# A change to a kernel

A Trainium2 kernel in raw Bass. Each change is traced through the code before it is run; then its result is given, and at the end why.

## The inputs

From the reference program:

~~~python
D_MODEL = 1024
BATCH = 1
SEQ = 256
DEPTH = 4
CHUNK = 64
Q_BLOCK = 128
N_MIXERS = 3
N_FOX = (DEPTH + 2) // 3
N_GLA = (DEPTH + 1) // 3
N_HGRN = DEPTH // 3
EPS = 1e-6
FOX_HEADS = 16
FOX_HEAD_DIM = D_MODEL // FOX_HEADS
FOX_IN = 4 * D_MODEL + FOX_HEADS
GLA_HEADS = 4
GLA_DK = D_MODEL // 2 // GLA_HEADS
GLA_DV = D_MODEL // GLA_HEADS
GLA_RANK = 16
GLA_TAU = 16.0
GLA_IN = 2 * GLA_HEADS * GLA_DK + 2 * D_MODEL + GLA_RANK
HGRN_EXPAND = 128
HGRN_HEADS = D_MODEL // HGRN_EXPAND
HGRN_DV = D_MODEL // HGRN_HEADS
HGRN_IN = 4 * D_MODEL
PEER_HEADS = 8
PEER_NKEYS = 128
PEER_EXPERTS = PEER_NKEYS * PEER_NKEYS
PEER_DQ = 256
PEER_TOPK = 16
PEER_TOKEN_BLOCK = 128
kernel_name = "hybrid_fox_gla_hgrn2_peer_trunk"
_drawn_inputs = setup_inputs
def setup_inputs(seed: int = 0) -> dict:
    key = jax.random.key(seed)
    ks = jax.random.split(key, 24)
    nrm = jax.random.normal
    D = D_MODEL
    f32 = jnp.float32
    return {
        "x": nrm(ks[0], (BATCH, SEQ, D), f32),
        "norm_mix": 1.0 + 0.05 * nrm(ks[1], (DEPTH, D), f32),
        "norm_ffn": 1.0 + 0.05 * nrm(ks[2], (DEPTH, D), f32),
        "fox_w_in": nrm(ks[3], (N_FOX, D, FOX_IN), f32) * D ** -0.5,
        "fox_b_f": 2.0 + 0.5 * nrm(ks[4], (N_FOX, FOX_HEADS), f32),
        "fox_q_gain": 1.0 + 0.05 * nrm(ks[5], (N_FOX, FOX_HEAD_DIM), f32),
        "fox_k_gain": 1.0 + 0.05 * nrm(ks[6], (N_FOX, FOX_HEAD_DIM), f32),
        "fox_w_out": nrm(ks[7], (N_FOX, D, D), f32) * D ** -0.5,
        "gla_w_in": nrm(ks[8], (N_GLA, D, GLA_IN), f32) * D ** -0.5,
        "gla_w_up": nrm(ks[9], (N_GLA, GLA_RANK, GLA_HEADS * GLA_DK), f32) * GLA_RANK ** -0.5,
        "gla_b_alpha": 0.1 * nrm(ks[10], (N_GLA, GLA_HEADS * GLA_DK), f32),
        "gla_out_gain": 1.0 + 0.05 * nrm(ks[11], (N_GLA, GLA_HEADS, GLA_DV), f32),
        "gla_w_out": nrm(ks[12], (N_GLA, D, D), f32) * D ** -0.5,
        "hgrn_w_in": nrm(ks[13], (N_HGRN, D, HGRN_IN), f32) * D ** -0.5,
        "hgrn_lb_logits": 0.5 * nrm(ks[14], (DEPTH, D), f32),
        "hgrn_out_gain": 1.0 + 0.05 * nrm(ks[15], (N_HGRN, HGRN_HEADS, HGRN_DV), f32),
        "hgrn_w_out": nrm(ks[16], (N_HGRN, D, D), f32) * D ** -0.5,
        "peer_w_q": nrm(ks[17], (DEPTH, D, PEER_HEADS * PEER_DQ), f32) * D ** -0.5,
        "peer_sub_keys": nrm(ks[18], (DEPTH, PEER_HEADS, 2, PEER_NKEYS, PEER_DQ // 2), f32) * (PEER_DQ // 2) ** -0.5,
        "peer_u": nrm(ks[19], (DEPTH, PEER_EXPERTS, D), f32) * D ** -0.5,
        "peer_v": nrm(ks[20], (DEPTH, PEER_EXPERTS, D), f32) * (PEER_HEADS * PEER_TOPK) ** -0.5,
    }
def setup_inputs(seed=0):
    import zlib
    import numpy as np
    out = dict(_drawn_inputs(seed))
    spreads = {}
    factors = {'fox_k_gain': 2.739}
    for name, (base, spread) in spreads.items():
        noise = np.random.default_rng([zlib.crc32(name.encode()), seed]).standard_normal(out[name].shape)
        drawn = base * np.exp(spread * noise) if base else spread * noise
        out[name] = __import__('jax').numpy.asarray(drawn.astype(out[name].dtype))
    for name, factor in factors.items():
        out[name] = (out[name] * factor).astype(out[name].dtype)
    return out
~~~

## The kernel

This version passes the check below. Parts that the changes do not touch are left out, as marked.

~~~python
from contextlib import ExitStack
import numpy as np
import concourse.bass as bass
from concourse import mybir
ALU = mybir.AluOpType
ACT = mybir.ActivationFunctionType
F32 = mybir.dt.float32
F32R = mybir.dt.float32r
U32 = mybir.dt.uint32
BF16 = mybir.dt.bfloat16
F16 = mybir.dt.float16
AX = mybir.AxisListType
P = 128
D = 1024
SEQ = 256
TT = SEQ // P
DC = D // P
DEPTH = 4
EPS = 1e-6
NEG = -1e30
FOX_HEADS, FOX_DH = 16, 64
GLA_HEADS, GLA_DK, GLA_RANK, GLA_TAU = 4, 128, 16, 16.0
HGRN_HEADS = 8
PH, NK, TOPK = 8, 128, 16
GATE_SCALE = 2.0 ** 14
NCH = NK
HALF = NCH // 2
LEVELS = 7
TB = 16
GB = SEQ // TB
GL = 2 * GB + 2
RAW, HI, LO = 4, 4, 2
EARLY = range(6)
LATE = range(6, DC)
# ... lines 35 to 40 stand in the diff
PICKS_AT = 60
CAND_BLOCKS = ((0, 2, 16, 0), (2, 5, 8, 32), (5, 16, 2, 56))
NCAND = 78
U_BANKS = (2, 3, 4, 5)
QUERY_BANKS = (4, 5, 7)
SUMMED = 2 * PH - 2
KIND = ["fox", "gla", "hgrn", "fox"]
GROUPS = {"fox": 4, "gla": 3, "hgrn": 4}
SMALL = {"fox": 1, "gla": 1, "hgrn": 0}
POWERS = {"fox": 5, "gla": 4, "hgrn": 4}
HEADS = {"fox": FOX_HEADS, "gla": GLA_HEADS, "hgrn": HGRN_HEADS}
HANDED = [(0, 0), (1, 1), (2, 2), (4, 4)]
BANKS = (4, 0)
class Plan:
    def __init__(self):
        self.layers = []
        n = ev = tq = gu = fox = pw = 0
        for l, kind in enumerate(KIND):
            L = {"l": l, "kind": kind, "ev": ev, "tq": tq, "gu": gu, "fox": fox, "lin": l - fox, "pw": pw}
            L["small"] = n
            n += SMALL[kind]
            L["in"] = n
            n += GROUPS[kind] * DC
            L["out"] = n
            n += DC
            L["wq"] = n
            n += 2 * PH
            L["u"] = n
            n += NCH
            L["v"] = n
            n += NCH
            L["end"] = n
            ev += 4 * (GROUPS[kind] - (kind == "fox"))
            tq += 2 if kind == "gla" else 4
            if kind == "fox":
                fox += 1
            else:
                L["masks"] = [(L["out"] + 1 + tt) % HI for tt in range(TT)]
                gu += 2 * HEADS[kind]
            pw += POWERS[kind]
            self.layers.append(L)
        self.slabs = n
# ... lines 83 to 88 left out
for _name, _w in (("mix", DEPTH * DC), ("ffn", DEPTH * DC), ("gla_gain", DC), ("hgrn_gain", DC),
                  ("qg", 2), ("kg", 2), ("bf", 2), ("lb", DEPTH * DC)):
# ... lines 91 to 116 left out
def build(nc, stream, x, prm_d, wup_d, sk_d, out):
    N = PLAN.slabs
    with ExitStack() as ctx:
# ... lines 120 to 124 left out
        xx = sb("xx", [P, DC, 2, SEQ], F32R)
        xhi, xlo = xx[:, :, 0, :], xx[:, :, 1, :]
# ... lines 127 to 148 left out
        ps = ctx.enter_context(nc.psum_tensor("ps", [P, 8, 512], F32))
        s_raw = [sem(f"s_raw{i}") for i in range(RAW)]
        s_hi, s_lo, s_used = sem("s_hi"), sem("s_lo"), sem("s_used")
        s_x, s_prm, s_const = [sem(f"s_x{tt}") for tt in range(TT)], sem("s_prm"), sem("s_const")
        s_tp, s_xhi, s_xlo = sem("s_tp"), sem("s_xhi"), sem("s_xlo")
        s_dg, s_rr, s_xt, s_nhi, s_nlo = sem("s_dg"), sem("s_rr"), sem("s_xt"), sem("s_nhi"), sem("s_nlo")
        s_fin, s_res, s_ssa, s_ss, s_sq = (sem(n) for n in ("s_fin", "s_res", "s_ssa", "s_ss", "s_sq"))
# ... lines 156 to 244 left out
            with eng.Fori(lo4, hi4) as i:
                for s in range(4):
                    body(i, s, i * 4 + s)
            for s in range(4):
                body(hi4, s, 4 * hi4 + s)
        def log_gate(L, h, tt=None):
            return xx[:, h] if tt is None else xx[:, h, :, tt * P:(tt + 1) * P]
        def early_heads(L):
            return HEADS[L["kind"]] * len(EARLY) // DC
        def chunk(j):
            return H[:, j, :] if isinstance(j, int) else H[:, bass.ds(j, 1), :].rearrange("p c t -> p (c t)")
        @block.sync
        def _(sp):
            for tt in range(TT):
                sp.dma_start(resid[:, tt, :], x[tt * P:(tt + 1) * P, :]).then_inc(s_x[tt], 16)
            for s in range(RAW):
                sp.dma_start(raw[:, s, :], stream[s]).then_inc(s_raw[s], 16)
            def load(n, s):
                sp.wait_ge(s_lo, n - RAW + 1)
                sp.dma_start(raw[:, s, :], stream[bass.ds(n, 1)].rearrange("o p c -> p (o c)")
                             if not isinstance(n, int) else stream[n]).then_inc(s_raw[s], 16)
            def load_run(a, b):
                lo4 = -(-a // RAW)
                for n in range(a, min(lo4 * RAW, b)):
                    load(n, n % RAW)
                hi4 = b // RAW
                if hi4 > lo4:
                    with sp.Fori(lo4, hi4) as i:
                        for s in range(RAW):
                            load(i * RAW + s, s)
                for n in range(max(lo4, hi4) * RAW, b):
                    load(n, n % RAW)
            def load_half_columns(n0):
                for j in range(DC):
                    n, nh, c = n0 + j, j // 4, 2 * (j % 4)
                    sp.wait_ge(s_lo, n - RAW + 1)
                    sp.dma_start(raw[:, n % RAW, :].rearrange("p (c w) -> p c w", c=2),
                                 stream[n0 + c:n0 + c + 2, :, nh * 512:(nh + 1) * 512].rearrange("c p w -> p c w")
                                 ).then_inc(s_raw[n % RAW], 16)
            at = RAW
            for n0 in SPLIT_GATES:
                load_run(at, n0)
# ... lines 287 to 295 stand in the diff
        def _(pool):
            chain = [0]
            def link(ins):
                chain[0] += 1
                ins.then_inc(s_pc, 1)
                pool.wait_ge(s_pc, chain[0])
            pool.dma_start(prm[:], prm_d).then_inc(s_prm, 16)
            link(nc.gpsimd.memset(ident[:], 0.0))
            nc.gpsimd.affine_select(out=ident[:], in_=ident[:], compare_op=ALU.not_equal, fill=1.0,
                                    base=0, pattern=[[-1, P]], channel_multiplier=1).then_inc(s_const, 1)
            pool.wait_ge(s_const, 1)
            link(nc.gpsimd.memset(minus_half, -0.5))
            link(nc.gpsimd.memset(ones[:], 1.0))
            link(nc.gpsimd.tensor_copy(identb[:], ident[:]))
            link(nc.gpsimd.memset(BIG0, -1.0))
            link(nc.gpsimd.affine_select(out=BIG0[:, 0:P], in_=BIG0[:, 0:P], compare_op=ALU.is_ge, fill=0.0,
                                         base=0, pattern=[[1, P]], channel_multiplier=-1))
            link(nc.gpsimd.tensor_copy(nur[:], BIG0[:, 0:P]))
            link(nc.gpsimd.iota(BIG0[:, P:P + 2 * TOPK], pattern=[[1, TOPK], [0, 2]], base=0, channel_multiplier=0,
                                allow_small_or_imprecise_dtypes=True))
            link(nc.gpsimd.tensor_copy(iap[:].rearrange("p a b -> p (a b)"), BIG0[:, P:P + 2 * TOPK]))
            link(nc.gpsimd.iota(BIG0[:, 0:P], pattern=[[1, P]], base=0, channel_multiplier=0,
                                allow_small_or_imprecise_dtypes=True))
            link(nc.gpsimd.tensor_copy(iota16[:], BIG0[:, 0:P]))
            link(nc.gpsimd.memset(maskb[:], 0.0))
            link(nc.gpsimd.affine_select(out=maskb[:], in_=maskb[:], compare_op=ALU.is_ge, fill=NEG,
                                         base=0, pattern=[[-1, P]], channel_multiplier=1))
            nc.gpsimd.memset(sm[:, 59:60], 0.0).then_inc(s_const, 1)
            def keep(ap, pattern, base, cm):
                link(nc.gpsimd.affine_select(out=ap, in_=ap, compare_op=ALU.is_ge, fill=0.0,
                                             base=base, pattern=pattern, channel_multiplier=cm))
            norms = [0]
            def norm_power(out_, in_):
                norms[0] += 1
                pool.wait_ge(s_ss, norms[0])
                nc.gpsimd.tensor_tensor(out_, in_, minus_half.broadcast_to([P, in_.shape[1]]), ALU.pow).then_inc(s_sq, 1)
            def split_first(n0):
                for n in (n0, n0 + 1):
                    if n:
                        pool.wait_ge(s_lo, n)
                    pool.wait_ge(s_hi, n + 1)
                    if n >= LO:
                        pool.wait_ge(s_used, n - LO + 1)
                    nc.gpsimd.tensor_tensor(lo[:, n % LO, :], raw[:, n % RAW, :], hi[:, n % HI, :],
                                            ALU.subtract).then_inc(s_lo, 1)
            def fox_constants(L):
                qg = PRM["qg"] + L["fox"]
                if L["l"] == 0:
                    pool.wait_ge(s_prm, 16)
                    link(nc.gpsimd.tensor_tensor(esel[:], ident[:, 0:FOX_HEADS], ident[:, 32:32 + FOX_HEADS], ALU.add))
# ... lines 346 to 374 left out
            for L in PLAN.layers:
# ... lines 376 to 394 left out
                else:
                    for tt in range(TT):
                        pool.wait_ge(s_used, L["out"] - 2 + tt)
# ... lines 398 to 405 left out
        def _(act):
# ... lines 407 to 411 left out
            def round_slab(n, base):
                k = base % RAW
                act.wait_ge(s_raw[k], landed(n, base))
                if not (isinstance(n, int) and n < HI):
                    act.wait_ge(s_used, n - HI + 1)
                nc.scalar.copy(hi[:, base % HI, :], raw[:, k, :]).then_inc(s_hi, 1)
            def landed(n, base):
                return 16 * (n // RAW + 1) if isinstance(n, int) else (n + (RAW - base % RAW)) * (16 // RAW)
            def transposed(tau, gain, chunks=range(DC)):
                for c in chunks:
                    act.wait_ge(s_tp, DC * tau + (c | 1) + 1)
                    nc.scalar.activation(xhi[:, c, :], ps[:, c // 2, (c % 2) * SEQ:(c % 2 + 1) * SEQ], ACT.Copy,
                                         scale=1.0 if gain is None else prm[:, gain + c:gain + c + 1]
                                         ).then_inc(s_xhi, 1)
            def squares(r):
                act.wait_ge(s_res, 4 * r + 4)
# ... lines 428 to 431 left out
            def evacuate(L, g):
# ... lines 433 to 437 left out
                act.wait_ge(s_used, L["in"] + DC * (g + 1))
                if g == 0:
                    act.wait_ge(s_sq, L["pw"] + 1)
                for tt in (1, 0) if L["kind"] == "fox" and g == 2 else (0, 1):
                    for nh in range(2):
                        nc.scalar.activation(PR[:, tt, g * D + nh * 512:g * D + (nh + 1) * 512],
                                             ps[:, BANKS[g % 2] + 2 * tt + nh, :], fn,
                                             scale=MIX_SCALE[:, tt:tt + 1]).then_inc(s_ev, 1)
            def project_in(L):
                G = GROUPS[L["kind"]]
                for n in range(L["small"] + 2, L["out"] + 1):
# ... lines 449 to 451 left out
                    g, k = divmod(n - L["in"] - 2, DC)
# ... lines 453 to 461 left out
            def rounded_log_gate(L, h):
                act.wait_ge(s_used, L["in"] + (GROUPS[L["kind"]] - 1) * DC + h + 1)
# ... lines 464 to 579 left out
            for L in PLAN.layers:
# ... lines 581 to 604 left out
                for c in range(2 * PH):
# ... lines 606 to 608 left out
                    if c < SUMMED:
                        act.wait_ge(s_used, L["wq"] + c + 1)
                        nc.scalar.copy(QT[:, c, :], ps[:, QUERY_BANKS[c % 3], SEQ:2 * SEQ]).then_inc(s_qc, 1)
                act.wait_ge(s_used, L["wq"] + 2 * PH)
                nc.scalar.copy(QT[:, SUMMED:2 * PH, :].rearrange("p c t -> p (c t)"),
                               ps[:, QUERY_BANKS[SUMMED % 3], :]).then_inc(s_cev, 1)
                n0 = L["u"]
                for q in range(4):
                    act.wait_ge(s_xt, DC * l + 2 * q + 2)
                    nc.scalar.copy(xhi[:, 2 * q:2 * q + 2, :], XT[:, 2 * q:2 * q + 2, :]).then_inc(s_nhi, 1)
                def u_pair(i, s):
                    act.wait_ge(s_used, i * 4 + (L["u"] + s + 1))
                    nc.scalar.activation(H[:, bass.ds(i * 4 + (s - 1), 2), :].rearrange("p c t -> p (c t)"),
                                         ps[:, 4 + s // 2, :], ACT.Gelu).then_inc(s_cev, 1)
                def u_steps(j0, j1):
                    with act.Fori(j0 // 4, j1 // 4) as i:
                        for s in range(4):
                            round_slab(i * 4 + (n0 + s + 2), n0 + s + 2)
# ... lines 627 to 640 left out
                def corrections(i, b):
                    act.wait_ge(s_used, i * 4 + (L["u"] + 2 * b + 2))
# ... lines 643 to 647 left out
                def sum_step(i, s, first=False):
                    round_slab(i * 4 + (n0 + s + 2), n0 + s + 2)
# ... lines 650 to 664 left out
                n0 = L["v"]
                def round_w(j, s, wait=True):
                    if wait:
                        act.wait_ge(s_used, j + (n0 - 3))
                    nc.scalar.copy(xhi[:, s, :], chunk(j)).then_inc(s_whi, 1)
                for half in range(2):
                    j0 = half * HALF
                    act.wait_ge(s_hm, GL * l + 2 + (half + 1) * GB)
                    for s in range(2):
                        if half == 0:
                            act.wait_ge(s_xfree, 2 * l + s + 1)
                        round_w(j0 + s, s, wait=half == 1)
                    if half == 0:
                        gelu_sums(NCH // 4 - 1, 0)
                        corrections(NCH // 4 - 1, 1)
                    def v_step(i, s, k):
                        n = k + (n0 + j0 + 2)
                        if not isinstance(i, int) or n < N:
                            round_slab(n, n0 + s + 2)
                        if not isinstance(i, int) or i == 0 or s < 2:
                            round_w(k + (j0 + 2), (s + 2) % 4, wait=not (isinstance(i, int) and half == 0 and k < 2))
                        if half == 0 and isinstance(i, int) and i == 0 and s == 0:
                            gelu_sums(NCH // 4 - 1, 1)
                    steps(act, HALF, v_step, first=True)
        @block.vector
        def _(dve):
            chain = [0]
            def mark(ins):
                chain[0] += 1
                ins.then_inc(s_dve, 1)
            def join():
                dve.wait_ge(s_dve, chain[0])
            def link(ins):
                mark(ins)
                join()
            def split_slab(n, base):
                dve.wait_ge(s_hi, n + 1)
                if not (isinstance(n, int) and n < LO):
                    dve.wait_ge(s_used, n - LO + 1)
                nc.vector.tensor_tensor(lo[:, base % LO, :], raw[:, base % RAW, :], hi[:, base % HI, :],
                                        ALU.subtract).then_inc(s_lo, 1)
            def transposed(tau, gain, chunks=range(DC)):
                for c in chunks:
                    dve.wait_ge(s_xhi, DC * tau + (c | 1) + 1)
                    nc.vector.scalar_tensor_tensor(
                        out=xlo[:, c, :], in0=ps[:, c // 2, (c % 2) * SEQ:(c % 2 + 1) * SEQ],
                        scalar=1.0 if gain is None else prm[:, gain + c:gain + c + 1], in1=xhi[:, c, :],
                        op0=ALU.mult, op1=ALU.subtract).then_inc(s_xlo, 1)
            def mean_squares(out_, in_, n):
                nc.vector.tensor_scalar(out_, in_, 1.0 / n, EPS, ALU.mult, ALU.add).then_inc(s_ss, 1)
# ... lines 715 to 728 stand in the diff
            def scale_diagonals(stage):
                dve.wait_ge(s_sq, ab["rows"])
                scale = {"mix": MIX_SCALE, "ffn": FFN_SCALE}[stage]
                for tt in range(TT):
                    ins = nc.vector.tensor_scalar(DG[stage][:, tt, :], ident[:], scale[:, tt:tt + 1], None, ALU.mult)
                ins.then_inc(s_dg, 1)
                ab["rr"] += 1
            def scale_rows(stage, bank):
                dve.wait_ge(s_rr, ab["rr"])
                link(nc.vector.tensor_copy(RB[stage], ps[:, bank, 0:SEQ]))
            def scaled_chunk(l, c):
                gain = PRM["ffn"] + DC * l + c
                nc.vector.scalar_tensor_tensor(
                    out=XT[:, c, :], in0=ps[:, c // 2, (c % 2) * SEQ:(c % 2 + 1) * SEQ],
                    scalar=prm[:, gain:gain + 1], in1=RB["ffn"], op0=ALU.mult, op1=ALU.mult).then_inc(s_xt, 1)
            def query_sum(l, c):
                dve.wait_ge(s_qc, SUMMED * l + c + 1)
                nc.vector.tensor_tensor(QT[:, c, :], ps[:, QUERY_BANKS[c % 3], 0:SEQ], QT[:, c, :],
                                        ALU.add).then_inc(s_qs, 1)
            def scaled_low(l, q):
                dve.wait_ge(s_nhi, 4 * l + q + 1)
                w = slice(2 * q, 2 * q + 2)
                nc.vector.tensor_tensor(xlo[:, w, :], XT[:, w, :], xhi[:, w, :], ALU.subtract).then_inc(s_nlo, 1)
            def forget_gates(L):
                bias = prm[0:FOX_HEADS, PRM["bf"] + L["fox"]:PRM["bf"] + L["fox"] + 1]
                dve.wait_ge(s_used, L["small"] + 1)
                scale_rows("mix", 1)
                link(nc.vector.tensor_tensor(LFT[0:16, :], ps[0:16, 0, 0:SEQ], RB["mix"][0:16, :], ALU.mult))
                link(nc.vector.tensor_scalar(LFT[0:16, :], LFT[0:16, :], bias, None, ALU.add))
                nc.vector.scalar_tensor_tensor(out=LFA[0:16, :], in0=LFT[0:16, :], scalar=-1.0, in1=LFT[0:16, :],
                                               op0=ALU.mult, op1=ALU.min).then_inc(s_da, 1)
                ab["da"] += 1
            def log_forget(L):
                ab["ab"] += 1
                dve.wait_ge(s_ab, ab["ab"])
                nc.vector.scalar_tensor_tensor(out=LFB[0:16, :], in0=LFT[0:16, :], scalar=0.0, in1=LFA[0:16, :],
                                               op0=ALU.min, op1=ALU.subtract).then_inc(s_lf, 1)
            def norm_qk(L, k):
                f = L["fox"]
                def square(side, tt):
                    dve.wait_ge(s_ev, L["ev"] + 4 * (side + 1))
                    v = PR[:, tt, side * D:(side + 1) * D]
                    mark(nc.vector.tensor_tensor(SCR[:, tt * D:(tt + 1) * D], v, v, ALU.mult))
                def head_sums(side, tt):
                    join()
                    mark(nc.vector.tensor_reduce(
                        QS[:, 32 * side + 16 * tt:32 * side + 16 * tt + 16],
                        SCR[:, tt * D:(tt + 1) * D].rearrange("p (h d) -> p h d", d=FOX_DH), AX.X, ALU.add))
# ... lines 777 to 810 left out
            def fox_core(L):
# ... lines 812 to 820 left out
                sig = lambda half: PR[:, :, 3 * D + half * 512:3 * D + (half + 1) * 512]
                def gate_out_of_psum(half):
                    dve.wait_ge(s_used, gate_slab + 4 * (half + 1))
                    for tt in range(TT):
                        nc.vector.tensor_scalar(sig(half)[:, tt, :], ps[:, 6 + tt, :], MIX_SCALE[:, tt:tt + 1],
                                                -87.0 if half == 0 else None, ALU.mult,
                                                *((ALU.max,) if half == 0 else ())).then_inc(s_fg, 1)
                def one_plus():
                    dve.wait_ge(s_fe, 2 * f + 1)
                    mark(nc.vector.tensor_scalar(sig(0), sig(0), 1.0, None, ALU.add))
# ... lines 831 to 875 left out
            def gla_gates(L, k):
                lg = LG[:, :, 0:512]
                if k == 4:
                    dve.wait_ge(s_used, L["small"] + 1)
# ... lines 880 to 898 left out
            def bound_logits():
                lb = prm[:, PRM["lb"]:PRM["lb"] + DEPTH * DC].rearrange("p (r c) -> p r c", c=DC)
                e, m = LBC[:, 0:32].rearrange("p (r c) -> p r c", c=DC), LBC[:, 32:40]
                link(nc.vector.tensor_reduce(m, lb.rearrange("p r c -> p c r"), AX.X, ALU.max))
                nc.vector.tensor_tensor(e, lb, m.unsqueeze(1).broadcast_to([P, DEPTH, DC]),
                                        ALU.subtract).then_inc(s_lbd, 1)
            def hgrn_bounds():
# ... lines 906 to 910 left out
                link(nc.vector.tensor_reduce(r, e.rearrange("p r c -> p c r"), AX.X, ALU.add))
                link(nc.vector.reciprocal(r, r))
                link(nc.vector.tensor_tensor(e, e, r.unsqueeze(1).broadcast_to([P, DEPTH, DC]), ALU.mult))
                link(nc.vector.tensor_copy(m, e[:, 0, :]))
                for j in range(1, i + 1):
                    link(nc.vector.tensor_tensor(m, m, e[:, j, :], ALU.add))
                nc.vector.tensor_tensor(lbs[:], m, e[:, 0, :], ALU.subtract).then_inc(s_lb, 1)
            def hgrn_bound_rows():
                dve.wait_ge(s_lbr, 1)
                nc.vector.tensor_copy(LBR.rearrange("p (b c) -> p b c", b=2), ps[:, 0:2, :]).then_inc(s_lbc, 1)
                nc.vector.tensor_scalar(OML.rearrange("p (b c) -> p b c", b=2), ps[:, 0:2, :], -1.0, 1.0,
                                        ALU.mult, ALU.add).then_inc(s_lbc, 1)
                dve.wait_ge(s_lbc, 2)
            def hgrn_gates(L, k):
# ... lines 925 to 930 left out
                if k in (22, 23):
                    tt = k - 22
                    join()
                    nc.vector.tensor_tensor(SCR2[:, tt, :], SCR2[:, tt, :], LBR, ALU.add).then_inc(s_da, 1)
                    ab["da"] += 1
                if k in (24, 25):
                    tt = k - 24
                    dve.wait_ge(s_da, ab["da"])
                    nc.vector.tensor_scalar(PR[:, tt, D:2 * D], SCR2[:, tt, :], -1.0, 1.0,
                                            ALU.mult, ALU.add).then_inc(s_hk, 1)
# ... lines 941 to 944 left out
            def linear_core(L):
# ... lines 946 to 966 left out
                for u in range(U + 1):
# ... lines 968 to 992 left out
                    if u >= 1:
# ... lines 994 to 996 left out
                        half = ps[:, 2 + 2 * (w % 2):4 + 2 * (w % 2), :].rearrange("p b (l t) -> p b l t", t=P)
# ... lines 998 to 1003 left out
                        nc.vector.copy_predicated(slots, picked[:, 0:4, :], half[:, 0]).then_inc(s_gm, 1)
                        dve.wait_ge(s_gs, g + 1)
                        dve.wait_ge(s_gm, g + 1)
                        ins = nc.vector.copy_predicated(slots, picked[:, 4:8, :], half[:, 1])
                        if kind == "gla":
                            link(ins)
                            ins = nc.vector.tensor_tensor(SS[:, w % 2], slots[:, 0:2, :], slots[:, 2:4, :], ALU.add)
# ... lines 1011 to 1038 left out
            def route(L, tt, spend):
# ... lines 1040 to 1052 left out
                for a0, a1, nb, at in CAND_BLOCKS:
                    na = a1 - a0
                    ins = nc.vector.tensor_tensor(
                        ch[:, :, at:at + na * nb].rearrange("p h (a b) -> p h a b", b=nb),
                        v[:, :, 0, a0:a1].unsqueeze(3).broadcast_to([P, PH, na, nb]),
                        v[:, :, 1, 0:nb].unsqueeze(2).broadcast_to([P, PH, na, nb]), ALU.add)
# ... lines 1059 to 1072 left out
                link(nc.vector.tensor_tensor(rows[:, 0, :], rows[:, 0, :], rows[:, 1, :], ALU.add))
                link(nc.vector.scalar_tensor_tensor(out=pos, in0=rows[:, 0, :], scalar=-416.0, in1=pos,
                                                    op0=ALU.add, op1=ALU.add))
# ... lines 1076 to 1090 left out
                for side in range(2):
# ... lines 1092 to 1101 left out
                    for w in (1024, 512, 256):
                        link(nc.vector.tensor_tensor(EQH[:, 0:w], EQH[:, 0:w], EQH[:, w:2 * w], ALU.add))
                        spend(70 + w // 2)
                    k2 = EQH[:, 0:256].rearrange("p (a k h) -> p a k h", a=2, h=PH)
                    link(nc.vector.tensor_tensor(ROUT[tt][:, side, :].rearrange("p (h k) -> p k h", k=TOPK),
                                                 k2[:, 0], k2[:, 1], ALU.add))
                    spend(210)
            def gate(L, tt):
                l, EX = L["l"], EXS[tt]
                dve.wait_ge(s_gn, TT * l + tt + 1)
                link(nc.vector.tensor_reduce(ZS[:, 8:16], EX, AX.X, ALU.add))
# ... lines 1113 to 1117 left out
            def split_w(k, n, s):
                dve.wait_ge(s_whi, n)
                nc.vector.tensor_tensor(xlo[:, s, :], chunk(k), xhi[:, s, :], ALU.subtract).then_inc(s_wlo, 1)
# ... lines 1121 to 1124 left out
            def key_one_hots(i, half, at):
                dve.wait_ge(s_g, i + (at + 2))
                nc.vector.tensor_tensor(ohg[:, 1].rearrange("p t (a b) -> p t a b", b=2),
                                        pairs(iota16[:, half * HALF:(half + 1) * HALF], HALF),
# ... lines 1129 to 1138 left out
            def weigh(i, half, at):
                dve.wait_ge(s_g, i + (at + 3))
                v = H[:, half * HALF:(half + 1) * HALF, bass.ds(i * TB, TB)]
# ... lines 1142 to 1145 left out
            for tt in range(TT):
                dve.wait_ge(s_x[tt], 16)
                nc.vector.memset(sm[:, 60 + tt:61 + tt], 0.0).then_inc(s_res, 2)
            dve.wait_ge(s_prm, 16)
            dve.wait_ge(s_const, 2)
            for L in PLAN.layers:
# ... lines 1152 to 1191 left out
                residual(2 * l + 1, L["wq"], FOX_BANKS if kind == "fox" else ROW_BANKS)
# ... lines 1193 to 1238 left out
                feed()
                row_one_hots(0)
                gated(0, 2 * GB * l)
                while fed[0] <= L["u"] + HALF:
                    feed()
                for half in range(2):
                    n0 = (L["u"] + HALF, L["v"])[half]
                    at, eq = g0 + half * GB, 2 * GB * l + half * GB
                    if half == 1:
                        split_w(0, NCH * l + 1, 0)
                    def sums(n, b):
                        dve.wait_ge(s_uc, n)
                        w = H[:, NCH - 4 + b:NCH - 2 + b, :]
                        nc.vector.tensor_tensor(w, ps[:, U_BANKS[b]:U_BANKS[b] + 2, 0:SEQ], w, ALU.add).then_inc(s_uh, 1)
                    def g_step(i, s, k):
                        first, last = isinstance(k, int) and k < 4, isinstance(k, int) and k >= HALF - 4
                        following = (0, 1, at + GB, eq + GB) if last else (i + 1, half, at, eq)
                        more = not (half == 1 and last)
                        split_slab(k + (n0 + 1), n0 + s + 1)
                        if half == 0 and (s == 2 or s == 0 and not first):
                            sums(i * 2 + (HALF // 2 * l + s // 2), 2 - s)
                        if half == 1 and first and s == 0:
                            sums(HALF // 2 * (l + 1), 2)
                        if half == 1 and not (isinstance(k, int) and k == HALF - 1):
                            split_w(k + 1, k + (NCH * l + 2), (s + 1) % 4)
                        if s == 1:
                            if first:
                                dve.wait_ge(s_cev, (1 + HALF) * l + 1 + HALF // 2 * (half + 1))
                            weigh(i, half, at)
                        if more and s == 1:
                            key_one_hots(*following[:3])
                        if more and s == 2:
                            row_one_hots(following[0])
                        if more and s == 3:
                            gated(following[0], following[3])
                    steps(dve, HALF, g_step, first=True)
                n0 = L["v"] + HALF
                dve.wait_ge(s_wlo, NCH * l + HALF)
                split_w(HALF, NCH * l + HALF + 1, 0)
                def v_step(i, s, k):
                    if not (isinstance(k, int) and k == HALF - 1):
# ... lines 1280 to 1286 stand in the diff
                nc.tensor.matmul(out_, lh, rh, start=start, stop=False)
                nc.tensor.matmul(out_, lh, rl, start=False, stop=False)
                return nc.tensor.matmul(out_, ll, rh, start=False, stop=stop)
            def row_step(n, base, c, bank, start, stop, tau=None, banks=None, free=()):
                if tau is not None:
                    pe.wait_ge(s_xlo, DC * tau + c + 1)
                pe.wait_ge(s_lo, n + 1)
                for tt in range(TT):
                    t = slice(tt * P, (tt + 1) * P)
                    for nh in range(2):
                        w = slice(nh * 512, (nh + 1) * 512)
                        o = bank + 2 * tt + nh if banks is None else banks[2 * tt + nh]
                        if free:
                            pe.wait_ge(*free[2 * tt + nh])
                        ins = product(ps[:, o, :], xhi[:, c, t], xlo[:, c, t],
                                      hi[:, base % HI, w], lo[:, base % LO, w], start, stop)
                ins.then_inc(s_used, 1)
            def col_step(n, base, out_, tau=None, freed=()):
                pe.wait_ge(s_lo, n + 1)
                for c in range(DC):
                    if tau is not None:
                        pe.wait_ge(s_xlo, DC * tau + c + 1)
                    w = slice(c * P, (c + 1) * P)
                    ins = product(out_, hi[:, base % HI, w], lo[:, base % LO, w], xhi[:, c, :], xlo[:, c, :],
                                  c == 0, c == DC - 1)
                    if c in freed:
                        ins.then_inc(s_xfree, 1)
                ins.then_inc(s_used, 1)
            def sum_col_step(n, base, bank, freed=(), tau=None):
                pe.wait_ge(s_lo, n + 1)
                for c in range(DC):
                    if tau is not None:
                        pe.wait_ge(s_xlo, DC * tau + c + 1)
                    w = slice(c * P, (c + 1) * P)
                    nc.tensor.matmul(ps[:, bank, :], hi[:, base % HI, w], xx[:, c, :, :].rearrange("p a t -> p (a t)"),
                                     start=c == 0, stop=False)
                    ins = nc.tensor.matmul(ps[:, bank, 0:SEQ], lo[:, base % LO, w], xhi[:, c, :],
                                           start=False, stop=c == DC - 1)
                    if c in freed:
                        ins.then_inc(s_xfree, 1)
# ... lines 1327 to 1342 stand in the diff
            def resid_transposed(r, tt, chunks, added):
                pe.wait_ge(s_res, 4 * r + added)
                for c in chunks:
                    ins = tile_transposed(c, tt, resid[:, tt, :])
                    if tt == 1:
                        ins.then_inc(s_tp, 1)
            def scale_spread(stage, bank):
                for tt in range(TT):
                    ins = nc.tensor.matmul(ps[:, bank, tt * P:(tt + 1) * P], ones[:].broadcast_to([P, P]),
                                           DG[stage][:, tt, :], start=True, stop=True)
                ins.then_inc(s_rr, 1)
            def tile_transposed(c, tt, rows):
                o = (c % 2) * SEQ + tt * P
                return nc.tensor.transpose(ps[:, c // 2, o:o + P], rows[:, c * P:(c + 1) * P], ident[:])
            def transposed(chunks, src):
                for c in chunks:
                    for tt in range(TT):
                        ins = tile_transposed(c, tt, src(tt))
                    ins.then_inc(s_tp, 1)
            def project_in(L):
                kind, tau = L["kind"], 3 * L["l"]
                for n in range(L["small"], L["in"]):
                    pe.wait_ge(s_xlo, DC * tau + 2)
                    col_step(n, n, ps[:, 0, 0:SEQ], tau)
                for g in range(GROUPS[kind] - (kind == "fox")):
                    if kind == "fox" and g == 2:
                        pe.wait_ge(s_ct, L["fox"] + 1)
                    if g == 1:
                        pe.wait_ge(s_xlo, DC * (tau + 1))
                        if kind == "hgrn":
                            pe.wait_ge(s_lbc, 2)
                        else:
                            pe.wait_ge(s_da, HANDED[L["l"]][0] + 1)
                    if g >= 2:
                        pe.wait_ge(s_ev, L["ev"] + 4 * (g - 1))
                    for c in range(DC):
                        n = L["in"] + g * DC + c
                        row_step(n, n, c, BANKS[g % 2], c == 0, c == DC - 1, tau if g == 0 else None)
                        if kind != "hgrn" and n == L["in"] + 2:
                            pe.wait_ge(s_dg, 2 * L["l"] + 1 - (L["l"] > 2))
                            scale_spread("mix", 1)
                        if kind == "fox":
# ... lines 1385 to 1401 left out
            def chunks_transposed(L, banks, at=0):
                for b in banks:
# ... lines 1404 to 1427 left out
            def fox(L):
# ... lines 1429 to 1435 left out
                def gate_piece(p):
                    j, q = divmod(p, 2)
                    n, half, c = gate_slab + j, j // 4, 2 * (j % 4) + q
                    if q == 0:
                        pe.wait_ge(s_lo, n + 1)
                    w = slice(q * 512, (q + 1) * 512)
                    for tt in range(TT):
                        t = slice(tt * P, (tt + 1) * P)
# ... lines 1444 to 1447 left out
                        ins = product(ps[:, 6 + tt, :], xhi[:, c, t], xlo[:, c, t],
                                      hi[:, n % HI, w], lo[:, n % LO, w], c == 0, c == DC - 1)
                    if q == 1:
                        ins.then_inc(s_used, 1)
# ... lines 1452 to 1502 left out
            def fox_out(L):
# ... lines 1504 to 1507 left out
                for c in range(DC - 1):
# ... lines 1509 to 1511 left out
                    row_step(L["out"] + c, L["out"] + c, c, None, c == 0, False, tau, FOX_BANKS, free if c == 0 else ())
                pe.wait_ge(s_xlo, DC * (tau + 1))
                last_step(L["out"] + DC - 1, DC - 1, FOX_BANKS, 2 * L["l"] + 1)
            def linear_out(L):
                units = L["gu"] + 2 * HEADS[L["kind"]]
                free = (s_gr, units), (s_gr, units), (s_gc, units // 2), (s_go, units)
                for c in range(DC - 1):
# ... lines 1519 to 1521 left out
                    row_step(L["out"] + c, L["out"] + c, c, BANKS[0], c == 0, False, 3 * L["l"] + 1, None,
                             free if c == 0 else ())
                pe.wait_ge(s_xlo, DC * (3 * L["l"] + 2))
                last_step(L["out"] + DC - 1, DC - 1, ROW_BANKS, 2 * L["l"] + 1)
            def linear(L):
# ... lines 1527 to 1556 left out
                def scores(u):
# ... lines 1558 to 1571 left out
                    t = slice(tt * P, (tt + 1) * P)
# ... lines 1573 to 1599 left out
            def key_scores(L, tt, queries=None):
                for b in range(4):
                    for q in range(4):
                        c = 4 * b + q
                        if queries is not None and c % 2 == 0:
# ... lines 1605 to 1620 left out
            resid_transposed(0, 0, range(DC), 2)
            resid_transposed(0, 1, range(DC), 4)
            for L in PLAN.layers:
# ... lines 1624 to 1641 left out
                        pe.wait_ge(s_dg, 2 * l + 2 - (l > 1))
                        scale_spread("ffn", 6)
                pe.wait_ge(s_sk, 16 * (l + 1))
                key_scores(L, 0, l)
                n0 = L["u"]
                def u_steps(j0, j1):
                    with pe.Fori(j0 // 4, j1 // 4) as i:
                        for s in range(4):
                            if s % 2 == 0:
                                pe.wait_ge(s_cev, i * 2 + (c0 + s // 2 - 1))
                            col_step(i * 4 + (n0 + s), n0 + s, ps[:, 4 + s // 2, (s % 2) * SEQ:(s % 2 + 1) * SEQ])
                def sum_step(i, s, first=False, last=False):
                    if s == 2 and first:
                        pe.wait_ge(s_cev, c0 + HALF // 2)
                    if s % 2 == 0 and not first:
                        pe.wait_ge(s_uh, i * 2 + (HALF // 2 * (l - 1) + s // 2 - 1))
                    sum_col_step(i * 4 + (n0 + s), n0 + s, U_BANKS[s], (0, 1) if last and s == 3 else ())
                    if s == 0:
                        g_product(i, 2 * GB * l - GB, GL * l - GB)
                pe.wait_ge(s_nlo, 4 * (l + 1))
                u_steps(0, SCORES_AT)
                pe.wait_ge(s_rt, 3 * (TT * l + 1))
                key_scores(L, 1)
                u_steps(SCORES_AT, PICKS_AT)
                pe.wait_ge(s_route, TT * (l + 1))
                for w in range(3):
                    for tt in range(TT):
                        o = (w % 2) * SEQ + tt * P
                        ins = nc.tensor.transpose(ps[:, 6 + w // 2, o:o + P], ROUT[tt][:, w, :], ident[:])
                    if w:
                        ins.then_inc(s_g, 1)
                u_steps(PICKS_AT, HALF)
                for s in range(4):
                    sum_step(HALF // 4, s, first=True)
                with pe.Fori(HALF // 4 + 1, NCH // 4 - 1) as i:
                    for s in range(4):
                        sum_step(i, s)
                for s in range(4):
                    sum_step(NCH // 4 - 1, s, last=True)
                for half in range(2):
                    n0 = L["v"] + half * HALF
# ... lines 1683 to 1691 stand in the diff
def slabs_of_rows(w):
    n = w.shape[1] // D
    return w.reshape(DC, P, n, D).transpose(2, 0, 1, 3).reshape(n * DC, P, D)
def slabs_of_columns(w):
    n = w.shape[1] // P
    return w.reshape(DC, P, n, P).transpose(2, 1, 0, 3).reshape(n, P, D)
def narrow_slab(w):
    return slabs_of_columns(np.concatenate([w, np.zeros((D, P - w.shape[1]), w.dtype)], axis=1))
def kernel(x, norm_mix, norm_ffn, fox_w_in, fox_b_f, fox_q_gain, fox_k_gain, fox_w_out,
           gla_w_in, gla_w_up, gla_b_alpha, gla_out_gain, gla_w_out,
           hgrn_w_in, hgrn_lb_logits, hgrn_out_gain, hgrn_w_out,
           peer_w_q, peer_sub_keys, peer_u, peer_v):
    import concourse.bacc as bacc
    from concourse.bass_utils import run_bass_kernel_spmd
    stream = np.empty((PLAN.slabs, P, D), np.float32)
    def put(n, slabs):
        stream[n:n + len(slabs)] = slabs
    w_in = {"fox": fox_w_in, "gla": gla_w_in, "hgrn": hgrn_w_in}
    w_out = {"fox": fox_w_out, "gla": gla_w_out, "hgrn": hgrn_w_out}
    for L in PLAN.layers:
        l, kind = L["l"], L["kind"]
        which = L["fox"] if kind == "fox" else 0
        wi, wo = np.asarray(w_in[kind][which]), np.asarray(w_out[kind][which])
        wide = GROUPS[kind] * D
        if SMALL[kind]:
            put(L["small"], narrow_slab(wi[:, wide:]))
        put(L["in"], slabs_of_rows(wi[:, :wide]))
        put(L["out"], slabs_of_rows(wo))
        put(L["wq"], slabs_of_columns(np.asarray(peer_w_q[l])))
        u = np.asarray(peer_u[l]).reshape(P, NCH, DC, P)
        put(L["u"], u.transpose(1, 3, 2, 0).reshape(NCH, P, D))
        put(L["v"], np.asarray(peer_v[l]).reshape(P, NCH, D).transpose(1, 0, 2))
    def columns(a):
        return np.asarray(a).reshape(-1, DC, P).transpose(2, 0, 1).reshape(P, -1)
    prm = np.zeros((P, NPRM), np.float32)
    for name, a in (("mix", norm_mix), ("ffn", norm_ffn), ("gla_gain", gla_out_gain), ("hgrn_gain", hgrn_out_gain),
                    ("lb", hgrn_lb_logits)):
        c = columns(a)
        prm[:, PRM[name]:PRM[name] + c.shape[1]] = c
    for name, a in (("qg", fox_q_gain), ("kg", fox_k_gain)):
        a = np.asarray(a)
# ... lines 1733 to 1735 left out
    sk = np.asarray(peer_sub_keys).transpose(0, 4, 1, 2, 3).reshape(DEPTH, P, 2 * PH * NK)
# ... lines 1737 to 1743 left out
~~~

## The check

Each version is built for the chip and then run in the instruction-level simulator with its race detector on. The run must end, and the outputs must be finite and agree with the reference within bounds. A version can fail by a data race, a semaphore race, a deadlock, NaN or inf, wrong values, a read of memory that it has not written, or a refusal by the build. The simulator fills memory that was never written with NaN and refuses most reads of bytes that still belong to an earlier tile.

## Change 1, to the kernel above

~~~diff
--- before.py
+++ after.py
@@ -35,6 +35,7 @@
 HALVES = (range(4), range(4, DC))
 FOX_BANKS = (6, 7, 4, 5)
 ROW_BANKS = (4, 5, 6, 7)
+V_BANKS = (0, 2, 1, 3)
 SCORES_AT = 24
 ROUTE_SHARE = 1600
 EXP_AT = 56
@@ -287,9 +288,9 @@
                 load_half_columns(n0)
                 at = n0 + DC
             load_run(at, N)
-            for b in range(4):
-                tt, w = b // 2, slice(b % 2 * 512, (b % 2 + 1) * 512)
-                sp.wait_ge(s_res, 4 * (2 * DEPTH) + b + 1)
+            for i in range(4):
+                tt, w = i % 2, slice(i // 2 * 512, (i // 2 + 1) * 512)
+                sp.wait_ge(s_res, 4 * (2 * DEPTH) + i + 1)
                 sp.dma_start(out[tt * P:(tt + 1) * P, w], resid[:, tt, w]).then_inc(s_out, 16)
             sp.wait_ge(s_out, 64)
         @block.gpsimd
@@ -715,14 +716,14 @@
                 ab["sq"] += 1
                 return ab["sq"]
             def residual(r, n, banks):
-                for b in range(4):
-                    tt, nh = divmod(b, 2)
-                    if b < 3:
-                        dve.wait_ge(s_fin, 3 * (r - 1) + b + 1)
+                for i in range(4):
+                    nh, tt = divmod(i, 2)
+                    if i < 3:
+                        dve.wait_ge(s_fin, 3 * (r - 1) + i + 1)
                     else:
                         dve.wait_ge(s_used, n)
                     w = resid[:, tt, nh * 512:(nh + 1) * 512]
-                    nc.vector.tensor_tensor(w, ps[:, banks[b], :], w, ALU.add).then_inc(s_res, 1)
+                    nc.vector.tensor_tensor(w, ps[:, banks[2 * tt + nh], :], w, ALU.add).then_inc(s_res, 1)
             def row_means(r):
                 dve.wait_ge(s_ssa, r + 1)
                 ab["rows"] = mean_squares(sm[:, 2:4], sm[:, 0:2], D)
@@ -1280,7 +1281,7 @@
                         split_slab(k + (n0 + 1), n0 + s + 1)
                         split_w(k + (HALF + 1), k + (NCH * l + HALF + 2), (s + 1) % 4)
                 steps(dve, HALF, v_step)
-                residual(2 * l + 2, L["end"], range(4))
+                residual(2 * l + 2, L["end"], V_BANKS)
         @block.tensor
         def _(pe):
             def product(out_, lh, ll, rh, rl, start, stop):
@@ -1327,16 +1328,16 @@
                 ins.then_inc(s_used, 1)
             def last_step(n, c, banks, r=None):
                 pe.wait_ge(s_lo, n + 1)
-                for b in range(4):
-                    tt, nh = divmod(b, 2)
+                for i in range(4):
+                    nh, tt = divmod(i, 2)
                     t, w = slice(tt * P, (tt + 1) * P), slice(nh * 512, (nh + 1) * 512)
-                    if b == 3 and r is not None:
+                    if i == 3 and r is not None:
                         resid_transposed(r, 0, range(4), 2)
-                    ins = product(ps[:, banks[b], :], xhi[:, c, t], xlo[:, c, t],
+                        resid_transposed(r, 1, range(4), 2)
+                    ins = product(ps[:, banks[2 * tt + nh], :], xhi[:, c, t], xlo[:, c, t],
                                   hi[:, n % HI, w], lo[:, n % LO, w], False, True)
-                    ins.then_inc(s_fin if b < 3 else s_used, 1)
+                    ins.then_inc(s_fin if i < 3 else s_used, 1)
                 if r is not None:
-                    resid_transposed(r, 1, range(4), 3)
                     resid_transposed(r, 0, range(4, 6), 3)
                     resid_transposed(r, 0, range(6, 8), 4)
                     resid_transposed(r, 1, range(4, 8), 4)
@@ -1683,9 +1684,9 @@
                     def v_step(i, s, k):
                         pe.wait_ge(s_wlo, k + (NCH * l + half * HALF + 1))
                         if half == 1 and isinstance(k, int) and k == HALF - 1:
-                            last_step(k + n0, s, range(4), 2 * l + 2 if l < DEPTH - 1 else None)
+                            last_step(k + n0, s, V_BANKS, 2 * l + 2 if l < DEPTH - 1 else None)
                             return
-                        row_step(k + n0, n0 + s, s, 0, isinstance(k, int) and half == 0 and k == 0, False)
+                        row_step(k + n0, n0 + s, s, None, isinstance(k, int) and half == 0 and k == 0, False, None, V_BANKS)
                         if half == 0 and s == 0:
                             g_product(i, 2 * GB * l + GB, GL * l + GB)
                     steps(pe, HALF, v_step, first=half == 0)
~~~

### Trace

1. The diff, hunk by hunk.
 - `V_BANKS = (0, 2, 1, 3)`: a new bank list, indexed `2 * tt + nh`.
 - SP output loop: the stored quarter becomes tt = i % 2, nh = i // 2, still on `s_res`.
 - `residual`: order (nh, tt), the same semaphores, bank `banks[2 * tt + nh]`.
 - Call `residual(2 * l + 2, L["end"], V_BANKS)`.
 - `last_step`: the same new order. Transposes of chunks 0 to 3 for tt 1 move ahead of the fourth product, and their wait drops from 3 to 2.
 - PE `v_step`: row steps and the last step use `V_BANKS`.

2. Order and counts. `nh, tt = divmod(i, 2)` gives (0,0), (0,1), (1,0), (1,1) as (nh, tt) for i = 0..3, in both `last_step` and `residual`. PE sends `s_fin` for i = 0, 1, 2 and `s_used` for i = 3. DVE waits `3 * (r - 1) + i + 1` for i < 3, then `s_used` at n. For r = 2 these are s_fin 4, 5, 6, then s_used = end. Each wait names the product that wrote its bank. `s_res` reaches 4r + i + 1 after quarter i.

3. Final stores. r = 8 is the last residual and s_res goes to 33..36. SP waits 32 + i + 1 and sends tt = i % 2, w = i // 2. For i = 1 that is tt 1, columns 0..511, which is residual's i = 1. The pairing closes.

4. Banks in the V phase. `V_BANKS[2 * tt + nh]` is 0 for (0,0), 1 for tt 1 nh 0, 2 for tt 0 nh 1, 3 for tt 1 nh 1, so banks go 0, 1, 2, 3 in the order of i. `row_step(..., None, ..., None, V_BANKS)` uses `banks[2 * tt + nh]`, the same map, and `free` stays empty. Start is true at half 0, k = 0, one group per bank, covering 512 columns. The accumulating step and the last step hit the same bank for each quarter, so no partial sum is misplaced.

5. Do transposes overwrite a bank before residual has read it? `tile_transposed` writes `ps[:, c // 2, ...]`. Chunks 0..3 go to banks 0 and 1, after s_res ≥ 4r + 2: quarters i = 0 and 1 have been read, exactly banks 0 and 1. Chunks 4, 5 go to bank 2 after 4r + 3, which is i = 2, bank 2. Chunks 6, 7 go to bank 3 after 4r + 4. The PSUM side is ordered. With FOX_BANKS or ROW_BANKS the products use 4..7 and the transposes 0..3, the same banks the old order used for the same chunks.

6. Do transposes read finished rows? tt 0, chunks 0..3 need quarter i = 0. tt 1, chunks 0..3 need i = 1, and the wait of 2 covers both. tt 0, chunks 4, 5 need i = 2, wait 3. The rest wait 4. The data is complete.

7. Deadlock? At i = 3 PE waits s_res 4r + 2, which needs s_fin for i = 0 and 1, both already issued by PE. DVE adds those without needing i = 3. No cycle.

8. `s_tp` moves. `resid_transposed` does `if tt == 1: ins.then_inc(s_tp, 1)`. Formerly every tt 1 transpose stood after the fourth product on PE. Now four increments, for chunks 0..3, are given before product i = 3 is issued. The consumer is ACT: `act.wait_ge(s_tp, DC * tau + (c | 1) + 1)` and then `nc.scalar.activation(xhi[:, c, :], ...)`. So `xhi[:, 0..3, :]` may be overwritten while product i = 3 is pending. Does that product read one of them?

9. Mixer output: `last_step(L["out"] + DC - 1, DC - 1, ...)` has c = 7. Chunk 7 of xhi is not among 0..3. After r = 2l + 1, xhi is refilled by ACT from XT after `s_xt`, which DVE sends in `scaled_chunk`, with RB["ffn"] built from row means after all four additions. That call closes.

10. V phase: `last_step(k + n0, s, V_BANKS, 2 * l + 2 ...)` at k = HALF - 1 = 63, so s = 63 % 4 = 3 and c = 3. Product i = 3 has tt = 1 and reads `xhi[:, 3, 128:256]` and `xlo[:, 3, 128:256]`. Chunk 3 is in the early group. For l = 0, r = 2, the next layer's tau is 3: s_tp passes 24 + 4 = 28 with chunk 3's tt 1 transpose, before product i = 3. ACT's wait for c = 3 is `8 * 3 + 4 = 28`, so it may write all of `xhi[:, 3, :]`, including columns 128..255, while PE has three 512-column matmuls on it still to run. In the old order PE completed product i = 3 first, since the Trainium skill's TensorE page states that matmuls start and complete in program order, so s_tp carried that ordering.

11. Does some other wait on ACT cover it? In the last `v_step`, `round_slab` for n = end + 1 waits s_used ≥ n - HI + 1 = end - 2. The last `round_w`, j = 127, waits s_used ≥ 127 + L["v"] - 3 = end - 4. Neither reaches `end`, which product i = 3 sends. `project_in` slab roundings begin at `small + 2`, where the wait is end - 1, also short of `end`. `squares(r)` waits s_res 4r + 4, which follows s_used = end through residual. If it stood before `transposed` it would order the write. The ACT layer loop that places the two, lines 581 to 604, is left out. The printed `transposed` carries only the s_tp wait, and MIX_SCALE, which the squares feed, is needed only later, at `evacuate` with g = 0 (`s_sq`).

12. xlo side: DVE writes `xlo[:, 3, :]` in its own `transposed`. If that follows `residual` on the DVE queue, residual's `s_used` wait at `end` already stands before it. Only the ACT write to xhi remains open. Chunks 0..2 of xhi were read last by steps 60..62, earlier on PE than the transposes, so those are ordered.

13. Weighing. Counts, banks, stores and waits all pair up. The exposed access is ACT's write of `xhi[:, 3, :]` against PE's fourth V product reading its tt 1 half. The increment that used to follow that product now precedes it, and no printed ACT wait reaches s_used = end. An unseen `squares` placed first would close it, so some chance of passing stays. The forecast is a data race on xhi chunk 3 at the end of layer 0's V phase.

Verdict before the run: it fails with a data race (chance of passing: 30 in 100).

### Result

The version failed with a data race.

~~~text
RaceCondition: Single-core race (core 0)
WRITE(xx) without proper synchronization with prior op READ(xx) which is PE instruction #6206, but this WRITE is only synchronized with PE instructions through #6204.
Prior Instruction I-12426 :  PE Matmult out=[dt.float32@ps_set+1536:[[4096, 128], [1, 512]]] in=[dt.float32r@lo_set+512:[[2048, 128], [1, 512]], dt.float32r@xx_set+1664:[[4096, 128], [1, 128]]] start_tensor_calc=False stop_tensor_calc=False tile_size=(128, 128) tile_position=(0, 0) 
Current Instruction I-1545 : ACT Activation wait:S[s_tp]>=28 out=[dt.float32r@xx_set+1536:[[4096, 128], [1, 256]]] in=[dt.float32@ps_set+768:[[4096, 128], [1, 256]], 0, dt.float32@prm_set+11:[[118, 128], [1, 1]], 0] func=ActivationFunctionType.Copy  update:S[s_xhi]++1
~~~

## Trying a fix

Steps 8 and 10 found it: the ACT write at `xx_set+1536` (`xhi[:, 3, :]`) waits only `s_tp>=28`, covering PE through #6204, not #6206's read at `+1664`. Chunk 3's tt 1 increment can be put behind the fourth product; splitting that transpose call suffices, with `last_step` serving all its callers.

~~~diff
--- before.py
+++ after.py
@@ -1334,9 +1334,10 @@
                     if i == 3 and r is not None:
                         resid_transposed(r, 0, range(4), 2)
-                        resid_transposed(r, 1, range(4), 2)
+                        resid_transposed(r, 1, range(3), 2)
                     ins = product(ps[:, banks[2 * tt + nh], :], xhi[:, c, t], xlo[:, c, t],
                                   hi[:, n % HI, w], lo[:, n % LO, w], False, True)
                     ins.then_inc(s_fin if i < 3 else s_used, 1)
                 if r is not None:
+                    resid_transposed(r, 1, range(3, 4), 2)
                     resid_transposed(r, 0, range(4, 6), 3)
                     resid_transposed(r, 0, range(6, 8), 4)
~~~

The 28th `s_tp` increment now follows the fourth product on PE, so ACT's wait covers both reads of `xhi[:, 3, 128:256]`. Chunks 0 to 2 were last read in earlier steps and stay early. Each call with `r` set still gives eight increments in chunk order, and the added wait of 2 is already satisfied. A left-out wait tied to the old quarter order is the remaining risk; the printed banks and counts agree, so passing is likely. Chance of passing: 89 in 100.

The patched version passed the check.

The run confirms that the write is ordered with chunk 3's increment behind the product; the patched version was not run on a chip. It cures the fault and keeps chunks 0 to 2 of tt 1 early. It gives up that place for chunk 3, and ACT's `(c | 1)` makes chunk 2's rounding wait too. The mixer call, with c = 7, is held back alike without need.

## Why change 1 failed

The rule is the code's semaphore order: an increment carried by a matmul or transpose covers the matmuls before it on PE, not those behind it. In the passing kernel `resid_transposed(r, 1, range(4), 3)` stood after all four products, so each `s_tp` increment in that `last_step` implied they were done. The Trainium skill's architecture page calls unsynchronised concurrent access a real hazard, so a chip has no order here either; whether the write wins there is not run.

The trace in hindsight. Steps 8 and 10 decided it. One detail in step 10 is false: "PE has three 512-column matmuls on it still to run". Only two of the product's three matmuls read `xhi`; the third, `nc.tensor.matmul(out_, ll, rh, ...)`, reads `xlo`.

Step 9 gives the wrong first refill. `s_tp` and `s_xlo` count three rounds to a layer, so by the counts ACT first refills `xhi` after r = 2l + 1 in `transposed`, on `s_tp`, in round 3l + 2; that call stands in left-out lines. The copy from `XT` comes later. The conclusion of step 9 holds: the write of chunk 7 needs all eight increments, the last four of which follow the fourth product, and the other chunks were last read in earlier steps.

Step 11 rested on left-out lines for `squares`; the failing run settles that no unseen ACT wait closed the write. Its remark that MIX_SCALE is needed only at `evacuate` leaves out DVE's `scale_diagonals`, which also waits for `s_sq`; the verdict does not rest on it. In step 13, "no printed ACT wait reaches s_used = end" is too wide: `evacuate` waits for `L["in"] + DC * (g + 1)`, which is past `end`, but too late to order this write. Step 12 assumed the DVE order, and the failing message did not test it. In the patched version the `xlo` write is ordered in any case, since DVE waits for `s_xhi`, which ACT gives after the later `s_tp` increment. The waits end - 2, end - 4 and end - 1 recount correctly.

To carry over. When instructions that signal a semaphore are moved ahead of another instruction on the same queue, recount what each consumer's threshold used to imply about that instruction's reads and writes, not only about the memory the moved instructions write.
